# A change to a kernel

A Trainium2 kernel in raw Bass. Each change is traced through the code before it is run; then its result is given, and at the end why.

## The inputs

From the reference program:

~~~python
D_MODEL = 1024
BATCH = 1
SEQ = 1024
DEPTH = 1
DEC_BATCH = 1
DEC_SEQ = 1024
PAST_LEN = 128
MIX_W = D_MODEL
POOL_W = MIX_W // 2
N_POOL = 4
POOL_GROUP = POOL_W // N_POOL
POOL_WINDOWS = (2, 4, 8, 16)
HEAD_DIM = 64
N_HEADS = (MIX_W - POOL_W) // HEAD_DIM
N_KV = 2
GROUP = N_HEADS // N_KV
Q_W = N_HEADS * HEAD_DIM
KV_W = N_KV * HEAD_DIM
IN_W = POOL_W + Q_W + 2 * KV_W
AX_DIM = HEAD_DIM // 2
ROPE_THETA = 10000.0
GRID_W = 64
Q_BLOCK = 128
D_FF = ((8 * D_MODEL // 3 + 255) // 256) * 256
PLE_DIM = 256
EPS = 1e-6
kernel_name = "hybrid_pool_gqa_axial_encoder"
_drawn_inputs = setup_inputs
def setup_inputs(seed: int = 0) -> dict:
    key = jax.random.key(seed)
    ks = jax.random.split(key, 24)
    f32 = jnp.float32
    def nrm(k, shape, scale):
        return jax.random.normal(k, shape, f32) * scale
    def gain(k, shape):
        return 1.0 + 0.05 * jax.random.normal(k, shape, f32)
    return {
        "x_prompt": nrm(ks[0], (BATCH, SEQ, D_MODEL), 1.0),
        "x_sample": nrm(ks[1], (DEC_BATCH, DEC_SEQ, D_MODEL), 1.0),
        "p_prompt": nrm(ks[2], (DEPTH, BATCH, SEQ, PLE_DIM), 1.0),
        "p_sample": nrm(ks[3], (DEPTH, DEC_BATCH, DEC_SEQ, PLE_DIM), 1.0),
        "ln_mix_pre": gain(ks[4], (DEPTH, D_MODEL)),
        "ln_mix_post": gain(ks[5], (DEPTH, D_MODEL)),
        "w_in": nrm(ks[6], (DEPTH, D_MODEL, IN_W), D_MODEL ** -0.5),
        "pool_w": nrm(ks[7], (DEPTH, N_POOL, POOL_GROUP, POOL_GROUP), POOL_GROUP ** -0.5),
        "pool_scale": gain(ks[8], (DEPTH, POOL_W)),
        "q_norm": gain(ks[9], (DEPTH, HEAD_DIM)),
        "k_norm": gain(ks[10], (DEPTH, HEAD_DIM)),
        "w_out": nrm(ks[11], (DEPTH, MIX_W, D_MODEL), MIX_W ** -0.5),
        "ln_ffn_pre": gain(ks[12], (DEPTH, D_MODEL)),
        "ln_ffn_post": gain(ks[13], (DEPTH, D_MODEL)),
        "w_gate": nrm(ks[14], (DEPTH, D_MODEL, D_FF), D_MODEL ** -0.5),
        "w_up": nrm(ks[15], (DEPTH, D_MODEL, D_FF), D_MODEL ** -0.5),
        "w_down": nrm(ks[16], (DEPTH, D_FF, D_MODEL), D_FF ** -0.5),
        "w_ple_proj": nrm(ks[17], (DEPTH, PLE_DIM, D_MODEL), PLE_DIM ** -0.5),
        "w_ple_gate": nrm(ks[18], (DEPTH, D_MODEL, D_MODEL), D_MODEL ** -0.5),
        "b_ple_gate": nrm(ks[19], (DEPTH, D_MODEL), 0.02),
    }
def setup_inputs(seed=0):
    import zlib
    import numpy as np
    out = dict(_drawn_inputs(seed))
    spreads = {}
    factors = {'q_norm': 8.0, 'k_norm': 8.0, 'b_ple_gate': 29.053}
    for name, (base, spread) in spreads.items():
        noise = np.random.default_rng([zlib.crc32(name.encode()), seed]).standard_normal(out[name].shape)
        drawn = base * np.exp(spread * noise) if base else spread * noise
        out[name] = __import__('jax').numpy.asarray(drawn.astype(out[name].dtype))
    for name, factor in factors.items():
        out[name] = (out[name] * factor).astype(out[name].dtype)
    return out
~~~

## The kernel

This version passes the check below. Parts that the changes do not touch are left out, as marked.

~~~python
import itertools
from collections import namedtuple
from contextlib import ExitStack, contextmanager
import numpy as np
import concourse.bass as bass
from concourse import mybir
F32 = mybir.dt.float32
F32R = mybir.dt.float32r
BF16 = mybir.dt.bfloat16
ALU = mybir.AluOpType
ACT = mybir.ActivationFunctionType
AX = mybir.AxisListType
P = 128
D = 1024
SEQ = 1024
NSEQ = 2
KT = D // P
NT = SEQ // P
# ... lines 19 to 28 left out
IN_W = POOL_W + Q_W + 2 * KV_W
GRID_W = 64
ROPE_THETA = 10000.0
DFF = 2816
PLE = 256
EPS = 1e-6
CH = 512
NCH = NSEQ * SEQ // CH
NP = 7
# ... lines 38 to 40 left out
FORM = (0, 2, 1, 4, 5, 3, 6)
NJ = DFF // P // 2
DPART = (3, 3, 3, 2)
DPART0 = (0, 3, 6, 9)
KG = KT // 2
Unit = namedtuple("Unit", "n seq down j part q nk fill")
def ffn_units():
    out = []
    for s in range(NSEQ):
        for j in range(NJ):
            out.append(Unit(len(out), s, False, j, 0, 0, KG, 5 * s))
        for part in range(len(DPART)):
            for q in range(2):
                out.append(Unit(len(out), s, True, 0, part, q, DPART[part], 5 * s + 1 + part))
    return out
UNITS = ffn_units()
NU = len(UNITS)
NST = NU * NP
LASTP = len(DPART) - 1
FIRST_OF = {u.fill: u.n for u in reversed(UNITS)}
NG = NJ
# ... lines 62 to 68 stand in the diff
    counts = [0]
    for u in UNITS:
        counts.append(counts[-1] + (3 if u.down and u.part else 0))
    return counts
POOL_ADDS = pool_add_counts()
def fill_pieces(f):
    nk = UNITS[FIRST_OF[f]].nk
# ... lines 76 to 82 stand in the diff
        POST_SQ = len(USES)
        USES += [("piece", 0)] * KT
        POST_X2 = len(USES)
        USES += [("row", n) for n in range(KT) for _ in range(2)]
# ... lines 87 to 93 stand in the diff
    def by(self, ins, n=1):
        ins.then_inc(self.sem, n)
        self.count += n
    @property
    def value(self):
# ... lines 99 to 110 left out
def misc_schedule():
# ... lines 112 to 121 left out
    return {k: n for n, k in enumerate(order)}
# ... lines 123 to 126 left out
POOL_STEPS = 2 * sum(n + 5 for n in range(NPOOL)) + 2 * (NH - 1) + 2 * (NT // 2)
AB_STEPS = 13
V_STEPS = 138
def encoder_layer(nc, x, p, ident_d, cos_d, sin_d, edge_d, g_mix_pre, g_mix_post, w_in, pool_w,
                  pool_scale, q_norm, k_norm, w_out, g_ffn_pre, g_ffn_post, w_gate, w_up, w_down,
# ... lines 132 to 138 stand in the diff
    with top:
        def sem(name):
            return top.enter_context(nc.semaphore(name))
        def sb(stack, name, shape, dt=F32):
            return stack.enter_context(nc.sbuf_tensor(name, shape, dt))
        ps = top.enter_context(nc.psum_tensor("ps", [P, 8, 512], F32))
# ... lines 145 to 154 left out
        waited = {e: sem(f"waited_{n}") for n, e in enumerate(
# ... lines 156 to 220 left out
        forms = sb(s_d, "forms", [P, 4, KG, P])
# ... lines 222 to 228 left out
        two = ExitStack()
        s_reg = ExitStack()
        reg = sb(s_reg, "reg", [P, KG, NP, 2, CH], F32R)
# ... lines 232 to 246 left out
        yrow = sb(s_ple, "yrow", [P, 2, NT, P])
        xr = sb(s_ple, "xr", [P, 2, SEQ])
        fb = sb(s_ple, "fb", [P, KT, SEQ])
        xb = sb(s_ple, "xb", [P, 2, SEQ])
        sqb = sb(s_ple, "sqb", [P, SEQ])
# ... lines 252 to 258 stand in the diff
        g11 = sb(two, "g11", [P, CH])
        stg = sb(two, "stg", [P, 3, 2 * CH])
        sumsq = sb(two, "sumsq", [P, SEQ])
        s_sum = ExitStack()
        sumhl = sb(s_sum, "sumhl", [P, 2, CH], F32R)
        s_sum.close()
        rnorm = sb(two, "rnorm", [P, SEQ])
        two.close()
        S = {n: sem(n) for n in (
# ... lines 268 to 274 left out
            "xd_in0", "xd_in1", "gains_in", "a_turned", "c_hi", "c_split", "mix_c0", "mix_done",
            "m_sum", "m_root", "mix_read", "x1_ready", "x1_sum", "x1_root", "h2_ready", "x1_turned", "x1_out",
            "h2_turned", "h2_out", "x1_stored", "h2_forms", "h2_st0", "h2_st1",
            "eps_set", "ones_set",
            "raw_w0", "raw_w1", "w_sums", "w_hi", "w_split", "step_done", "op_hi", "op_split",
# ... lines 280 to 305 stand in the diff
            if k < 2 or k >= KT:
                return raw[:, k % 2, 0:(IN_W if k < KT else D)], f"raw_in{k % 2}"
            if k < KT - 3:
                return early[:, k - 2, :], f"strip_in{k}"
            at = (k - KT + 3) * IN_W
            return heads[:].rearrange("p t h d -> p (t h d)")[:, at:at + IN_W], f"strip_in{k}"
# ... lines 312 to 317 left out
        def _(sp):
            def const(dst, src):
                sp.dma_start(dst, src).then_inc(consts_in, 16)
            def rows_in(n, slot):
                sp.dma_start(xs_a[:, slot, :], x[DS(n), :, :].rearrange("t p d -> p (t d)"))\
                    .then_inc(S[f"xa_in{slot}"], 16)
            def strip(k):
                src = w_in[k * P:(k + 1) * P, :] if k < KT else w_out[(k - KT) * P:(k - KT + 1) * P, :]
                dst, name = strip_place(k)
                sp.dma_start(dst, src).then_inc(S[name], 16)
# ... lines 328 to 344 left out
            with sp.Fori(0, NSEQ) as g:
# ... lines 346 to 369 left out
                def store(t, c, o):
                    n = g * NT + t
                    sp.wait_ge(S["x1_out"], n + 1)
                    sp.dma_start(x1t_d[DS(c), :, :, o:o + P].rearrange("c p k n -> p (c k) n"),
                                 x1t[:]).then_inc(S["x1_stored"], 16)
                def store_forms(t):
                    o, b = (t - NT // 2) * P, t % 2
                    sp.wait_ge(S["h2_forms"], g * (NT // 2) + t - NT // 2 + 1)
                    for m, rows in ((0, h2a[:, t - 4, 0:KG]), (5, h2a[:, t - 4, KG:KT]), (3, h2b[:, b, KG:KT]),
                                    (1, forms[:, 0]), (2, forms[:, 1]), (4, forms[:, 2]), (6, forms[:, 3])):
                        sp.dma_start(h2f_d[DS(g), :, m, :, o:o + P].rearrange("g p k n -> p (g k) n"),
                                     rows).then_inc(S[f"h2_st{b}"], 16)
                for t in range(NT):
# ... lines 383 to 386 left out
                    else:
                        rows_in((g * NT + NT + t % 2) % (NSEQ * NT), t % 2)
                    store(t, 2 * g + t // 4, (t % 4) * P)
                    if t > NT // 2:
                        store_forms(t - 1)
                store_forms(NT - 1)
                for k in range(KT - 3):
# ... lines 394 to 414 stand in the diff
                    if kind == "piece":
                        sp.wait_ge(S["stg_free"], PIECES[use - 2])
                    else:
                        sp.wait_ge(S["x2_out"], 16 * (n + 1))
                dst = stg[:, use % 3, 0:src.shape[1] * src.shape[2]]
                sp.dma_start(dst.rearrange("p (k n) -> p k n", n=src.shape[2]), src)\
# ... lines 421 to 446 stand in the diff
                             ev[:, tile]).then_inc(S[f"ev_out{tile}"], 16)
            def norm_in(u, i):
                if 1 <= u.j <= 3 and i in (0, 2, 4) and 3 * (u.j - 1) + i // 2 < KT:
                    n = 3 * (u.j - 1) + i // 2
                    if n == 0:
                        for k in range(3):
                            sp.wait_ge(S[f"ev_out{k}"], 16 * EV_OUT[k][FIRST_OF[5]])
                    stage_in(POST_SQ + n, f_d[0, :, n, :].rearrange("p (t n) -> p t n", t=2))
                if 6 <= u.j <= 9:
                    n = 2 * (u.j - 6) + (i >= 3)
                    if i in (0, 3):
                        stage_in(POST_X2 + 2 * n, f_d[0, :, n, :].rearrange("p (t n) -> p t n", t=2))
                        stage_in(POST_X2 + 2 * n + 1, x1t_d[0:2, :, n, :].rearrange("c p n -> p c n"))
                    if i in (2, 5):
                        sp.wait_ge(S["x2_sum"], n + 1)
                        sp.dma_start(x2_d[0, :, n, :], stg[:, (POST_X2 + 2 * n) % 3, :]).then_inc(S["x2_out"], 16)
            sp.wait_ge(S["x1_stored"], NSEQ * NT * 16)
# ... lines 464 to 473 stand in the diff
                for i in range(NP):
# ... lines 475 to 501 stand in the diff
                            fill_in(f, m)
            u = UNITS[-1]
            f_out(u, 0, "c_end", 0, 1)
            f_out(u, 2, "d_end", KG, 0)
            for k in range(3):
                sp.wait_ge(S[f"ev_out{k}"], 16 * EV_OUT[k][NU])
            sp.wait_ge(S["step_done"], NST)
# ... lines 509 to 565 left out
        def _(pool):
# ... lines 567 to 572 left out
            with repeat(pool, NSEQ, {step: POOL_STEPS}) as g:
                stages[pool] = (g, 0)
                stage_end(pool)
                def windows(job):
# ... lines 577 to 599 left out
                    at = 8 if hf == 0 else 512
# ... lines 601 to 609 left out
                    nc.gpsimd.tensor_tensor(mt_hl[:, 1, :], m[:, 8:520], mt_hl[:, 0, :].bitcast(F32),
                                            ALU.subtract).then_inc(S["m_ready"], 1)
                def add_parts(hc):
                    h, half = hc // 2, hc % 2
                    pool.wait_ge(S["misc_free"], g * NMISC + MISC[("o", hc)] + 1)
                    nc.gpsimd.tensor_tensor(heads[:, 4 * half:4 * half + 4, h, :], oparts[:, 0],
                                            oparts[:, 1], ALU.add).then_inc(S["o_added"], 1)
                def q_split(h, half):
# ... lines 618 to 620 left out
                    rows = heads[:, 4 * half:4 * half + 4, h, :]
                    go(nc.gpsimd.tensor_copy(qh[:, half, :, 0, :].bitcast(F32R), rows))
                    nc.gpsimd.tensor_tensor(qh[:, half, :, 1, :], rows, qh[:, half, :, 0, :],
                                            ALU.subtract).then_inc(S["qh_ready"], 1)
# ... lines 625 to 643 left out
                for t in range(NT // 2, NT):
# ... lines 645 to 649 left out
                    alone(pool)
                    nc.gpsimd.tensor_tensor(forms[:, 2], hi[:, KG:KT], hi[:, 0:KG], ALU.subtract)
                    go(nc.gpsimd.tensor_tensor(forms[:, 0], hi[:, 0:KG], lo[:, 0:KG], ALU.subtract))
                    go(nc.gpsimd.tensor_tensor(forms[:, 1], hi[:, KG:KT], forms[:, 0], ALU.subtract))
                    nc.gpsimd.tensor_tensor(forms[:, 3], lo[:, KG:KT], forms[:, 1], ALU.subtract)\
# ... lines 655 to 675 stand in the diff
                ins.then_inc(S["w_sums"], 1)
            def forms_of(u, which):
                n = NG * u.seq + u.j
                if which == 0:
                    pool.wait_ge(S["ff_done"], 4 * n + 3)
                    ins = nc.gpsimd.tensor_tensor(ev[:, 1, 1], ev[:, 1, 0], ev[:, 2, 0], ALU.subtract)
                elif which == 1:
                    pool.wait_ge(S["t_done"], 4 * n + 1)
                    ins = nc.gpsimd.tensor_tensor(ev[:, 2, 0], ev[:, 2, 0], g11[:], ALU.subtract)
                elif which == 2:
                    pool.wait_ge(S["t_done"], 4 * n + 2)
                    ins = nc.gpsimd.tensor_tensor(ev[:, 2, 1], ev[:, 1, 0], ev[:, 2, 0], ALU.subtract)
                else:
                    pool.wait_ge(S["ff_done"], 4 * n + 4)
                    pool.wait_ge(S["t_done"], 4 * n + 3)
                    ins = nc.gpsimd.tensor_tensor(ev[:, 0, 1], ev[:, 0, 0], ev[:, 2, 1], ALU.subtract)
                ins.then_inc(S["t_done"], 1)
            def add_base(u, which):
                pool.wait_ge(S["b_sum"], u.n + 1)
                t = acc[:, acc_at(u, (0, 2, 3)[which])]
                nc.gpsimd.tensor_tensor(t, t, ev[:, 0], ALU.add).then_inc(S["acc_sum"], 1)
            for which in range(4):
                if which == 3:
                    pool.wait_ge(S["w_split"], 2)
                sums(UNITS[0], which)
            for u in UNITS:
                nxt = UNITS[u.n + 1] if u.n + 1 < NU else None
                for i in range(NP):
# ... lines 704 to 714 left out
                    if not u.down and u.seq == 1 and 6 <= u.j <= 9 and i in (2, 5):
# ... lines 716 to 719 left out
                        nc.gpsimd.tensor_tensor(t, t, r, ALU.add).then_inc(S["x2_sum"], 1)
            for n in range(KT):
                pool.wait_ge(S["x2_scaled"], KT + n + 1)
                pool.wait_ge(S[f"xb_in{n % 2}"], 16 * (n // 2 + 1))
                nc.gpsimd.tensor_tensor(fb[:, n], fb[:, n], xb[:, n % 2], ALU.add).then_inc(S["fx_done"], 1)
        @block.tensor
        def _(pe):
# ... lines 727 to 741 left out
            with pe.Fori(0, NSEQ) as g:
# ... lines 743 to 749 left out
                def first_columns():
                    for k in range(KT):
                        pe.wait_ge(S["strip_split"], g * 16 + k + 1)
                        for out, at, n in ((ps[:, 4, 0:2 * KV_W], POOL_W + Q_W, 2 * KV_W),
# ... lines 754 to 757 left out
                            if k == KT - 1:
                                last.then_inc(S["u_done" if at == 0 else "kv_done"], 1)
# ... lines 760 to 870 left out
                def turn_a(t):
                    n = g * NT + t
                    pe.wait_ge(S["c_split"], n)
                    rows = heads[:, t].rearrange("p h d -> p (h d)")
# ... lines 875 to 892 left out
                def turn_back(t, which):
# ... lines 894 to 900 left out
                    src = (x1, h2)[which]
                    for k in range(KT):
                        last = turn(ps[:, 5 + k // 4, (k % 4) * P:(k % 4 + 1) * P], src[:, k * P:(k + 1) * P])
                    last.then_inc(S[("x1_turned", "h2_turned")[which]], 1)
# ... lines 905 to 921 left out
                turn_x(NT)
                turn_back(NT - 1, 1)
                stage_end(pe)
            def product(u, i):
# ... lines 926 to 932 stand in the diff
                    for k in range(u.nk):
                        for n, (a, e) in enumerate(((0, 0), (0, 1), (1, 0))):
                            last = nc.tensor.matmul(
                                ps[:, 2 * chain + m, :], ring[:, st % 3, a, m, k * P:(k + 1) * P],
                                reg[:, k, i, e, :], start=OPENS[i] and k == 0 and n == 0,
                                stop=k == u.nk - 1 and n == 2, skip_group_check=not OPENS[i])
                last.then_inc(S["step_done"], 1)
            def token_sums(t, src, bank):
                for e in range(2):
                    last = mm(ps[:, bank, :], ones[:], src[:, e, :], e == 0, e == 1)
# ... lines 943 to 1004 left out
            for n, done in enumerate(("a_end", "b_sum", "c_end", "d_end")):
                pe.wait_ge(S[done], NU)
# ... lines 1007 to 1015 left out
        def _(act):
            copy = lambda out, src, **k: nc.scalar.activation(out, src, ACT.Copy, **k)
# ... lines 1018 to 1031 left out
            def turned_hi(n, s):
                act.wait_ge(S["x_turned"], n + 1)
                act.wait_ge(S["q_done"], n + 1)
                copy(ht[:, s, 0].rearrange("p k n -> p (k n)"), pair(0)).then_inc(S["ht_hi"], 1)
# ... lines 1036 to 1038 left out
            with act.Fori(0, NSEQ) as g:
                stages[act] = (g, 0)
                def strip(k):
                    src, landed = strip_place(k)
                    act.wait_ge(S[landed], strips_landed(g, k))
                    if k < KT:
                        ins = copy(win[:, 0, k, :], src, scale=gin[:, k:k + 1])
                    elif k < KT + 4:
                        ins = copy(wout_a[:, 0, k - KT, :], src)
                    else:
                        ins = copy(wout_b[:, 0, k - KT - 4, :], src)
# ... lines 1050 to 1099 left out
                def q_out(h, half):
# ... lines 1101 to 1103 left out
                    copy(qs[:, h % 2, half * 512:(half + 1) * 512], ps[:, 7, :]).then_inc(S["misc_free"], 1)
                def o_out(hc):
# ... lines 1106 to 1108 left out
                    copy(ot[:], ps[:, 6, :]).then_inc(S["o_out"], 1)
# ... lines 1110 to 1158 left out
                def x1_out(t):
                    n = g * NT + t
                    act.wait_ge(S["x1_turned"], n + 1)
                    act.wait_ge(S["x1_stored"], n * 16)
                    copy(x1t[:].rearrange("p k n -> p (k n)"), pair(5)).then_inc(S["x1_out"], 1)
                def h2_out(t):
# ... lines 1165 to 1170 left out
                    at = h2a[:, t] if t < NT // 2 else h2b[:, b]
                    copy(at.rearrange("p k n -> p (k n)"), pair(5)).then_inc(S["h2_out"], 1)
# ... lines 1173 to 1188 left out
                post_b(NT - 1)
                x1_out(NT - 1)
                turned_hi(g * NT + NT, 0)
                h2_out(NT - 1)
                stage_end(act)
# ... lines 1194 to 1202 stand in the diff
            def fill_hi(f, i):
                u = UNITS[FIRST_OF[f]]
                if f:
                    act.wait_ge(S["step_done"], NP * (u.n - 1) + i + 1)
                for n, (k, size) in enumerate(fill_pieces(f)):
                    use = FILL_USE[f] + i * len(fill_pieces(f)) + n
                    act.wait_ge(S[f"stg_in{use % 3}"], 16 * (use // 3 + 1))
                    if f == 5 and k == 2:
                        act.wait_ge(S[("d_sum", "a_end", "c_end", "d_end")[i % 4]], u.n - (1 if i < 4 else 0))
                    copy(reg[:, k:k + size, i, 0, :],
                         stg[:, use % 3, 0:size * CH].rearrange("p (k n) -> p k n", n=CH)).then_inc(S["op_hi"], 1)
            def silu(u, which):
                n = NG * u.seq + u.j
                if which == 0:
                    act.wait_ge(S["step_done"], NP * u.n + 5)
                    if n:
                        act.wait_ge(S["t_done"], 4 * n)
                        act.wait_ge(S["g11_out"], 16 * n)
                    out, src = g11[:], ps[:, 0, :]
                else:
# ... lines 1223 to 1232 stand in the diff
                if 1 <= u.j <= 3 and i in (1, 3, 5) and 3 * (u.j - 1) + i // 2 < KT:
                    use = POST_SQ + 3 * (u.j - 1) + i // 2
                    act.wait_ge(S[f"stg_in{use % 3}"], 16 * (use // 3 + 1))
                    nc.scalar.activation(stg[:, use % 3, :], stg[:, use % 3, :], ACT.Square).then_inc(S["f_sq"], 1)
                if u.j == 5 and i == 0:
# ... lines 1238 to 1240 left out
            for st in range(-4, NST + 1):
                u, i = UNITS[min(max(st, 0) // NP, NU - 1)], st % NP
                inside = 0 <= st < NST
                if inside and i == 2:
                    middle(u)
                if st + 2 < NST and st >= -1:
                    weights_hi(st + 2)
                if st and i == 0:
# ... lines 1249 to 1266 stand in the diff
                b = m % 2
                act.wait_ge(S[f"ple_in{b}"], 32 * (m // 2 + 1))
                if m >= 2:
                    act.wait_ge(S["proj_done"], m - 1)
                copy(gsp[:, b, 0], graw[:, b])
                copy(psp[:, b, 0], praw[:, b]).then_inc(S["g_hi"], 1)
# ... lines 1273 to 1279 left out
            def y_rows(m):
# ... lines 1281 to 1284 left out
                copy(yrow[:, b].rearrange("p t n -> p (t n)"), pair(6)).then_inc(S["y_out"], 1)
            tile_hi(0)
            for k in range(KT):
                use = PLE_USE + k
                act.wait_ge(S[f"stg_in{use % 3}"], 16 * (use // 3 + 1))
                copy(x2r[:, k, 0], stg[:, use % 3, :]).then_inc(S["x2_hi"], 1)
            for m in range(2 * KT):
# ... lines 1292 to 1294 left out
                if m == KT - 1:
                    for k in range(KT):
# ... lines 1297 to 1301 left out
                        copy(x2r[:, k, 0], fb[:, k]).then_inc(S["x2_hi"], 1)
# ... lines 1303 to 1322 left out
        def _(dve):
# ... lines 1324 to 1337 left out
            def head_sums(src, h, done):
                a = tmp_a[:, 0:h, :]
                go(V.tensor_tensor(a, src, src, ALU.mult))
                V.tensor_reduce(small[:, 6:6 + h], a, AX.X, ALU.add).then_inc(done, 1)
            def head_norm_rope(src, h, gain, t, out, rooted, n):
# ... lines 1343 to 1347 left out
                two = lambda ap: ap.rearrange("p h (d e) -> p h d e", e=2)
# ... lines 1349 to 1366 left out
            with repeat(dve, NSEQ, {step: V_STEPS}) as g:
                stages[dve] = (g, 0)
                def strip(k):
                    dve.wait_ge(S["strip_hi"], g * 16 + k + 1)
                    if k < KT:
                        V.scalar_tensor_tensor(out=win[:, 1, k, :], in0=strip_place(k)[0],
                                               scalar=gin[:, k:k + 1], in1=f(win[:, 0, k, :]),
                                               op0=ALU.mult, op1=ALU.subtract).then_inc(S["strip_split"], 1)
# ... lines 1375 to 1431 left out
                for half in range(2):
                    rows = heads[:, 4 * half:4 * half + 4, 0, :]
# ... lines 1434 to 1438 left out
                for s in range(NSTEP):
# ... lines 1440 to 1442 left out
                    for half in range(2):
                        dve.wait_ge(S["p_hi"], 2 * (g * NSTEP + s) + half + 1)
                        at = (slice(None), (s // 4) % 2, slice(None), slice(4 * half, 4 * half + 4),
# ... lines 1446 to 1496 left out
            def weights_lo(st):
                u, i = UNITS[st // NP], st % NP
                dve.wait_ge(S["w_hi"], st + 1)
                V.tensor_tensor(ring_block(u, st, 1), weight_source(u, i), f(ring_block(u, st, 0)),
                                ALU.subtract).then_inc(S["w_split"], 1)
            def fill_lo(fill, i):
                pieces = fill_pieces(fill)
                for n, (k, size) in enumerate(pieces):
                    use = FILL_USE[fill] + i * len(pieces) + n
                    dve.wait_ge(S["op_hi"], FILL_PIECE[fill] + i * len(pieces) + n + 1)
# ... lines 1507 to 1510 left out
                dve.sem_inc(S["op_split"], 1)
            flat = lambda ap: ap.rearrange("p x n -> p (x n)")
            def g_tile(u):
                dve.wait_ge(S["a_mid"], u.n + 1)
                dve.wait_ge(S["step_done"], NP * u.n + 2)
                V.tensor_tensor(flat(ev[:, 0]), flat(ev[:, 0]), pair(2), ALU.add).then_inc(S["b_sum"], 1)
            def c22_middle(u):
                dve.wait_ge(S["step_done"], NP * u.n + 3)
# ... lines 1519 to 1527 left out
                if not u.down or u.part == LASTP:
                    dve.wait_ge(S["ev_out1"], 16 * EV_OUT[1][u.n])
                    dve.wait_ge(S["t_done"], 4 * NG * (u.seq + 1) if u.down else 4 * (NG * u.seq + u.j))
                V.tensor_tensor(flat(out), flat(base), pair(4), ALU.add).then_inc(S["c_mid"], 1)
            def c22_end(u):
                dve.wait_ge(S["step_done"], NP * u.n + 4)
                dve.wait_ge(S["c_mid"], u.n + 1)
                t = acc[:, acc_at(u, 0)] if u.down and u.part < LASTP else ev[:, 1]
                V.tensor_tensor(flat(t), flat(t), pair(6), ALU.add).then_inc(S["d_sum"], 1)
            def c11_end(u):
                dve.wait_ge(S["step_done"], NP * u.n + 5)
# ... lines 1539 to 1544 left out
                V.tensor_tensor(flat(out), flat(t), pair(0), ALU.add).then_inc(S["a_end"], 1)
            def c12_end(u):
                dve.wait_ge(S["step_done"], NP * u.n + 6)
# ... lines 1548 to 1558 left out
                V.tensor_tensor(flat(out), flat(base), pair(4), ALU.add).then_inc(S["c_end"], 1)
            def c21_end(u):
                dve.wait_ge(S["step_done"], NP * u.n + 7)
# ... lines 1562 to 1572 left out
                V.tensor_tensor(flat(out), flat(base), pair(6), ALU.add).then_inc(S["d_end"], 1)
            def gated(u, which):
                n = NG * u.seq + u.j
                dve.wait_ge(S["silu"], 4 * n + which + 1)
                if which == 0:
                    V.tensor_tensor(g11[:], g11[:], ps[:, 1, :], ALU.mult).then_inc(S["ff_done"], 1)
                    dve.wait_ge(S["ff_done"], 4 * n + 1)
                    dve.sem_inc(S["a_end"], 1)
# ... lines 1581 to 1586 stand in the diff
                    .then_inc(S["sum_split"], 1)
            def norm_step(u, i):
                if 1 <= u.j <= 4 and (u.j, i) != (1, 0) and i in (0, 2, 4):
                    n = 3 * (u.j - 1) + i // 2 - 1
                    if n < KT:
                        use = POST_SQ + n
                        dve.wait_ge(S["f_sq"], n + 1)
                        if n == 0:
                            go(V.tensor_copy(sumsq[:], stg[:, use % 3, :]))
# ... lines 1596 to 1606 left out
                if 6 <= u.j <= 9 and i in (1, 4):
                    n = 2 * (u.j - 6) + (i == 4)
                    use = POST_X2 + 2 * n
                    dve.wait_ge(S[f"stg_in{use % 3}"], 16 * (use // 3 + 1))
# ... lines 1611 to 1614 left out
            for st in range(-4, NST + 1):
                u, i = UNITS[min(max(st, 0) // NP, NU - 1)], st % NP
                inside = 0 <= st < NST
                before = UNITS[st // NP - 1] if st > 0 and i == 0 else None
# ... lines 1619 to 1622 left out
                if inside and i == 3:
                    c22_middle(u)
                if inside and i == 4:
                    c22_end(u)
                if inside and i == 5 and u.down and u.part:
                    c11_end(u)
                if inside and i == 6:
                    c12_end(u)
                if st + 2 < NST and st >= -1:
# ... lines 1632 to 1637 stand in the diff
                if inside and not u.down and i == 6:
# ... lines 1639 to 1646 stand in the diff
                b = m % 2
                dve.wait_ge(S["g_hi"], m + 1)
                V.tensor_tensor(gsp[:, b, 1], graw[:, b], f(gsp[:, b, 0]), ALU.subtract)
                V.tensor_tensor(psp[:, b, 1], praw[:, b], f(psp[:, b, 0]), ALU.subtract).then_inc(S["g_split"], 1)
            def tokens_lo(s):
                dve.wait_ge(S["pp_hi"], s + 1)
                for k in range(2):
                    last = V.tensor_tensor(pturn[:, k, 1], pair(2 + 2 * k), f(pturn[:, k, 0]), ALU.subtract)
                last.then_inc(S["pp_split"], 1)
            def y_sum(m):
# ... lines 1657 to 1666 left out
                V.tensor_tensor(t, t, xr[:, n % 2] if s == 0 else fb[:, n], ALU.add).then_inc(S["y_ready"], 1)
            tile_lo(0)
            for k in range(KT):
                use = PLE_USE + k
# ... lines 1671 to 1675 left out
            for m in range(2 * KT):
# ... lines 1677 to 1688 left out
                if m in (2, 3):
                    for k in range(4 * m - 8, 4 * m - 4):
                        dve.wait_ge(S["f_sq"], KT + k + 1)
                        if k == 0:
                            ins = V.tensor_copy(sumsq[:], sqb[:])
                        else:
                            dve.wait_ge(S["sq_done0"], k)
                            ins = V.tensor_tensor(sumsq[:], sumsq[:], sqb[:], ALU.add)
                        ins.then_inc(S["sq_done0"], 1)
                if m == 4:
                    dve.wait_ge(S["sq_done0"], KT)
                    go(V.tensor_copy(plehl[:, :, 0], sumsq[:].rearrange("p (t n) -> p t n", t=2)))
                    V.tensor_tensor(plehl[:, :, 1], sumsq[:].rearrange("p (t n) -> p t n", t=2),
                                    f(plehl[:, :, 0]), ALU.subtract).then_inc(S["sum_split"], 1)
# ... lines 1703 to 1727 left out
def kernel(x_prompt, x_sample, p_prompt, p_sample, ln_mix_pre, ln_mix_post, w_in, pool_w, pool_scale,
# ... lines 1729 to 1734 left out
    rows = lambda a, b, n: np.concatenate([np.asarray(a).reshape(NT, P, n), np.asarray(b).reshape(NT, P, n)])
# ... lines 1736 to 1750 left out
~~~

## The check

Each version is built for the chip and then run in the instruction-level simulator with its race detector on. The run must end, and the outputs must be finite and agree with the reference within bounds. A version can fail by a data race, a semaphore race, a deadlock, NaN or inf, wrong values, a read of memory that it has not written, or a refusal by the build. The simulator fills memory that was never written with NaN and refuses most reads of bytes that still belong to an earlier tile.

## Change 1, to the kernel above

~~~diff
--- before.py
+++ after.py
@@ -62,7 +62,7 @@
 def evict_counts(k):
     counts = [0]
     for u in UNITS:
-        counts.append(counts[-1] + (1 if not u.down else (1, 1, 2)[k] if u.part == LASTP else 0))
+        counts.append(counts[-1] + ((0, 1, 1)[k] if not u.down else (1, 1, 2)[k] if u.part == LASTP else 0))
     return counts
 EV_OUT = tuple(evict_counts(k) for k in range(3))
 def pool_add_counts():
@@ -76,7 +76,7 @@
     return [(k, min(2, nk - k)) for k in range(0, nk, 2)]
 FILL_USE = {}
 USES = []
-for _f in range(10):
+for _f in (0, 5):
     FILL_USE[_f] = len(USES)
     USES += [("piece", 0)] * (NP * len(fill_pieces(_f)))
     if _f == 5:
@@ -87,7 +87,10 @@
 PLE_USE = len(USES)
 USES += [("piece", 0)] * KT
 PIECES = tuple(itertools.accumulate([0] + [kind == "piece" for kind, _ in USES]))
-FILL_PIECE = tuple(itertools.accumulate([0] + [NP * len(fill_pieces(f)) for f in range(10)]))
+FILL_PIECE = {0: 0, 5: NP * len(fill_pieces(0))}
+HI_USES = 5
+def hi_landed(slot, uses):
+    return 16 * len(range(slot, uses, 3))
 class Signal:
     def __init__(self, sem, start=0):
         self.sem, self.base, self.count = sem, start, 0
@@ -132,7 +135,7 @@
                   w_proj, w_pgate, b_pgate, y):
     x1t_d = nc.dram_tensor("x1_turned", (NCH, P, KT, CH), F32, kind="Internal").ap()
     h2f_d = nc.dram_tensor("h2_forms", (NSEQ, P, NP, KG, CH), F32, kind="Internal").ap()
-    fff_d = nc.dram_tensor("ff_forms", (NSEQ, P, NP, NJ, CH), F32, kind="Internal").ap()
+    fff_d = nc.dram_tensor("ff_forms", (NSEQ, P, NP, NJ, 2, CH), F32, kind="Internal").ap()
     f_d = nc.dram_tensor("f_turned", (NSEQ, P, KT, SEQ), F32, kind="Internal").ap()
     x2_d = nc.dram_tensor("x2_turned", (NSEQ, P, KT, SEQ), F32, kind="Internal").ap()
     top = ExitStack()
@@ -252,7 +255,8 @@
         plehl = sb(s_ple, "plehl", [P, 2, 2, CH], F32R)
         s_ple.close()
         sb(two, "reg_all", [P, KG * NP * 2 * CH + 2 * CH])
-        wraw = sb(two, "wraw", [P, 2, 8 * CH])
+        wraw = sb(two, "wraw", [P, 3, 4 * CH])
+        fhi = sb(two, "fhi", [P, 3, 2, CH], F32R)
         ws = sb(two, "ws", [P, 2, 2, CH])
         ring = sb(two, "ring", [P, 3, 2, 2, CH], F32R)
         ev = sb(two, "ev", [P, 3, 2, CH])
@@ -280,26 +284,38 @@
             "stg_in0", "stg_in1", "stg_in2", "stg_free",
             "a_mid", "b_sum", "c_mid", "d_sum", "a_end", "c_end", "d_end", "acc_sum",
             "silu", "ff_done", "t_done", "g11_out", "ev_out0", "ev_out1", "ev_out2",
+            "f_hi", "f_lo", "raw_w2",
             "f_sq", "sum_split", "sum_done", "sum_root", "inv_done", "x2_scaled", "x2_sum", "x2_out",
             "ple_in0", "ple_in1", "xr_in0", "xr_in1", "p_in", "pp_turned", "pp_hi", "pp_split",
             "g_hi", "g_split", "gate_done", "proj_done", "sig_done", "prod_done", "y_ready",
             "y_turned", "y_out", "y_st0", "y_st1", "x2_hi", "x2_split", "x2_free", "fb_in", "xb_in0", "xb_in1",
             "sq_done0", "fx_done",
             "pads_set")}
+        later = {**{f"op_in{i}": ("strip_in" + str(i + 2), 48 if i < 3 else 32) for i in range(6)},
+                 "op_in6": ("xd_in0", 16 * NT), "fhi_out0": ("xd_in1", 16 * NT),
+                 "fhi_out1": ("x1_stored", 16 * NSEQ * NT), "fhi_out2": ("xa_in0", 16 * (NSEQ * (NT // 2) + 1))}
+        def on(name):
+            return S[later[name][0]]
+        def at_least(name, n):
+            return on(name), later[name][1] + n
         DS = lambda i, n=1: bass.ds(i, n)
-        gate_view = lambda b: wraw[:, b].rearrange("p (x h m k n) -> p x h m k n", x=2, h=2, m=2, k=KG)
-        down_view = lambda b: wraw[:, b].rearrange("p (h m k x n) -> p h m k x n", h=2, m=2, k=KG, x=2)
+        half_at = lambda u, m: (2 * u.n + m) % 3
+        gate_view = lambda u, m: wraw[:, half_at(u, m)].rearrange("p (h x k n) -> p h x k n", x=2, h=2, k=KG)
+        down_view = lambda u, m: wraw[:, half_at(u, m)].rearrange("p (h k x n) -> p h k x n", h=2, k=KG, x=2)
         def raw_block(u, nh, m):
             if u.down:
-                return down_view(u.n % 2)[:, nh, m, 0:u.nk].rearrange("p k x n -> p x k n")
-            return gate_view(u.n % 2)[:, :, nh, m]
+                return down_view(u, m)[:, nh, 0:u.nk].rearrange("p k x n -> p x k n")
+            return gate_view(u, m)[:, nh]
         def sum_block(u, which):
             return ws[:, which].rearrange("p x (k n) -> p x k n", n=P)[:, :, 0:u.nk]
         def ring_block(u, st, half):
             return ring[:, st % 3, half].rearrange("p x (k n) -> p x k n", n=P)[:, :, 0:u.nk]
         def weight_source(u, i):
-            return (raw_block(u, 0, 0), sum_block(u, 1), sum_block(u, 0), raw_block(u, 1, 0),
+            return (raw_block(u, 0, 0), sum_block(u, 1), raw_block(u, 1, 0), sum_block(u, 0),
                     raw_block(u, 0, 1), sum_block(u, 1), raw_block(u, 1, 1))[i]
+        def half_landed(u, m):
+            h = 2 * u.n + m
+            return S[f"raw_w{h % 3}"], sum(16 * (2 if UNITS[v // 2].down else 4) for v in range(h % 3, h + 1, 3))
         def acc_at(u, block):
             return 4 * u.q + block
         def strip_place(k):
@@ -394,21 +410,24 @@
                     sp.wait_ge(S[strip_place(k)[1]], (g + 1) * (5 if k < 2 else 1) * 16 + 16)
                     alone(sp)
                 stage_end(sp)
-            def weights_in(u):
-                b = u.n % 2
-                if u.n >= 2:
-                    sp.wait_ge(S["w_split"], NP * (u.n - 1))
+            def weights_in(u, m):
+                if u.n:
+                    before = 2 * u.n + m - 3
+                    if before >= 0:
+                        sp.wait_ge(S["w_split"], NP * (before // 2) + (NP if before % 2 else 3))
+                landed = S[f"raw_w{half_at(u, m)}"]
                 for nh in range(2):
-                    for m in range(2):
-                        if u.down:
-                            r0, c0 = (NJ * m + DPART0[u.part]) * P, (KG * nh + 2 * u.q) * P
-                            rows = w_down[r0:r0 + u.nk * P, c0:c0 + 2 * P].rearrange("(k p) n -> p k n", p=P)
-                            at = down_view(b)[:, nh, m, 0:u.nk].rearrange("p k x n -> p k (x n)")
-                        else:
-                            c0 = (u.j + NJ * nh) * P
-                            rows = (w_gate, w_up)[m][:, c0:c0 + P].rearrange("(k p) n -> p k n", p=P)
-                            at = gate_view(b)[:, m, nh].rearrange("p m k n -> p (m k) n")
-                        sp.dma_start(at, rows).then_inc(S[f"raw_w{b}"], 16)
+                    if u.down:
+                        r0, c0 = (NJ * m + DPART0[u.part]) * P, (KG * nh + 2 * u.q) * P
+                        sp.dma_start(down_view(u, m)[:, nh, 0:u.nk].rearrange("p k x n -> p k (x n)"),
+                                     w_down[r0:r0 + u.nk * P, c0:c0 + 2 * P].rearrange("(k p) n -> p k n", p=P))\
+                            .then_inc(landed, 16)
+                    else:
+                        c0 = (u.j + NJ * nh) * P
+                        for x, w in enumerate((w_gate, w_up)):
+                            sp.dma_start(gate_view(u, m)[:, nh, x],
+                                         w[m * KG * P:(m + 1) * KG * P, c0:c0 + P]
+                                         .rearrange("(k p) n -> p k n", p=P)).then_inc(landed, 16)
             def stage_in(use, src):
                 if use >= 3:
                     kind, n = USES[use - 3]
@@ -421,26 +440,42 @@
                     .then_inc(S[f"stg_in{use % 3}"], 16)
             def fill_in(f, i):
                 s, part = divmod(f, 5)
+                if part:
+                    k0, nk = DPART0[part - 1], DPART[part - 1]
+                    sp.wait_ge(S["step_done"], NP * (FIRST_OF[f] - 1) + i + 1)
+                    sp.dma_start(reg[:, 0:nk, i].rearrange("p k e n -> p k (e n)").bitcast(F32),
+                                 fff_d[s, :, FORM[i], k0:k0 + nk].rearrange("p k e n -> p k (e n)"))\
+                        .then_inc(on(f"op_in{i}"), 16)
+                    return
                 for n, (k, size) in enumerate(fill_pieces(f)):
-                    if part:
-                        k += DPART0[part - 1]
-                    src = (fff_d if part else h2f_d)[s, :, FORM[i], k:k + size, :]
-                    stage_in(FILL_USE[f] + i * len(fill_pieces(f)) + n, src)
+                    stage_in(FILL_USE[f] + i * len(fill_pieces(f)) + n, h2f_d[s, :, FORM[i], k:k + size, :])
             def forms_landed(f):
                 s, part = divmod(f, 5)
                 pairs = DPART0[part - 1] + DPART[part - 1]
-                for k in range(3):
+                for k in (1, 2):
                     sp.wait_ge(S[f"ev_out{k}"], 16 * EV_OUT[k][FIRST_OF[5 * s] + pairs])
                 sp.wait_ge(S["g11_out"], 16 * (NG * s + pairs))
-            def ff_out(u, which):
+                for k in range(3):
+                    sp.wait_ge(*at_least(f"fhi_out{k}", hi_landed(k, HI_USES * (NG * s + pairs))))
+            def ff_rows(u, at, forms, e):
+                return fff_d[u.seq, :, at:at + forms, u.j, e, :]
+            def hi_out(u, r):
                 n = NG * u.seq + u.j
-                if which == 3:
-                    sp.wait_ge(S["ff_done"], 4 * n + 1)
-                    sp.dma_start(fff_d[u.seq, :, FORM[0], u.j, :], g11[:]).then_inc(S["g11_out"], 16)
-                    return
-                sp.wait_ge(S["t_done"], 4 * n + (4, 1, 3)[which])
-                at = (5, 3, 1)[which]
-                sp.dma_start(fff_d[u.seq, :, at:at + 2, u.j, :], ev[:, which]).then_inc(S[f"ev_out{which}"], 16)
+                slot = (HI_USES * n + r) % 3
+                if r < 4:
+                    sp.wait_ge(S["f_hi"], 4 * n + r + 1)
+                else:
+                    sp.wait_ge(S["f_lo"], 4 * n + 4)
+                at, forms, e = ((0, 1, 0), (3, 2, 0), (1, 2, 0), (5, 2, 0), (5, 2, 1))[r]
+                src = fhi[:, slot] if forms == 2 else fhi[:, slot, 0:1]
+                sp.dma_start(ff_rows(u, at, forms, e), src.bitcast(F32)).then_inc(on(f"fhi_out{slot}"), 16)
+            def lo_out(u, r):
+                n = NG * u.seq + u.j
+                sp.wait_ge(S["f_lo"], 4 * n + r + 1)
+                if r == 0:
+                    sp.dma_start(ff_rows(u, 0, 1, 1), g11[:].unsqueeze(1)).then_inc(S["g11_out"], 16)
+                else:
+                    sp.dma_start(ff_rows(u, (0, 3, 1)[r], 2, 1), ev[:, r]).then_inc(S[f"ev_out{r}"], 16)
             def f_out(u, tile, done, row, half):
                 sp.wait_ge(S[done], u.n + 1)
                 sp.dma_start(f_d[u.seq, :, row + 2 * u.q:row + 2 * u.q + 2, half * CH:(half + 1) * CH],
@@ -464,10 +499,11 @@
             for b in range(2):
                 sp.wait_ge(S[f"h2_st{b}"], 32 * NP * NSEQ)
                 sp.wait_ge(S[f"xa_in{b}"], (NSEQ * (NT // 2) + 1) * 16)
-            weights_in(UNITS[0])
+            for m in range(2):
+                weights_in(UNITS[0], m)
             for i in range(2):
                 fill_in(0, i)
-            weights_in(UNITS[1])
+            weights_in(UNITS[1], 0)
             for i in range(2, NP):
                 fill_in(0, i)
             for u in UNITS:
@@ -475,27 +511,31 @@
                     if u.n and i == 0:
                         before = UNITS[u.n - 1]
                         if not before.down:
-                            ff_out(before, 1)
-                            ff_out(before, 2)
+                            for r in range(3):
+                                hi_out(before, r)
+                            lo_out(before, 0)
+                            lo_out(before, 1)
                         elif before.part == LASTP:
                             f_out(before, 0, "c_end", 0, 1)
                     if u.n and i == 1:
                         if not before.down:
-                            ff_out(before, 0)
+                            lo_out(before, 2)
+                            hi_out(before, 3)
+                            hi_out(before, 4)
                         elif before.part == LASTP:
                             f_out(before, 2, "d_end", KG, 0)
                     if u.down and u.part == LASTP and i == 5:
                         f_out(u, 1, "d_sum", KG, 1)
                     if u.down and u.part == LASTP and i == 6:
                         f_out(u, 2, "a_end", 0, 0)
-                    if not u.down and i == 6:
-                        ff_out(u, 3)
+                    if i == 1 and u.n + 1 < NU:
+                        weights_in(UNITS[u.n + 1], 1)
                     if i == 5 and u.n + 2 < NU:
-                        weights_in(UNITS[u.n + 2])
+                        weights_in(UNITS[u.n + 2], 0)
                     if not u.down and u.seq == 1:
                         norm_in(u, i)
                     for f, n in FIRST_OF.items():
-                        m = NP * u.n + i + 5 - NP * n
+                        m = NP * u.n + i + (6 if f % 5 else 5) - NP * n
                         if f and 0 <= m < NP:
                             if m == 0 and f % 5:
                                 forms_landed(f)
@@ -655,21 +695,22 @@
                         .then_inc(S["h2_forms"], 1)
                 stage_end(pool)
             def sums(u, which):
-                b, n = u.n % 2, u.n
+                n = u.n
                 s0, s1 = sum_block(u, 0), sum_block(u, 1)
                 if which == 0:
-                    pool.wait_ge(S[f"raw_w{b}"], 64 * (n // 2 + 1))
+                    pool.wait_ge(*half_landed(u, 0))
                     if n:
-                        pool.wait_ge(S["w_split"], NP * (n - 1) + 3)
-                    ins = nc.gpsimd.tensor_tensor(s0, raw_block(u, 1, 0), raw_block(u, 1, 1), ALU.add)
+                        pool.wait_ge(S["w_split"], NP * (n - 1) + 4)
+                    ins = nc.gpsimd.tensor_tensor(s0, raw_block(u, 0, 0), raw_block(u, 1, 0), ALU.subtract)
                 elif which == 1:
+                    pool.wait_ge(*half_landed(u, 1))
                     if n:
                         pool.wait_ge(S["w_split"], NP * (n - 1) + 6)
                     pool.wait_ge(S["w_sums"], 4 * n + 1)
-                    ins = nc.gpsimd.tensor_tensor(s1, s0, raw_block(u, 0, 0), ALU.subtract)
+                    ins = nc.gpsimd.tensor_tensor(s1, raw_block(u, 1, 1), s0, ALU.subtract)
                 elif which == 2:
-                    ins = nc.gpsimd.tensor_tensor(raw_block(u, 1, 0), raw_block(u, 0, 0), raw_block(u, 1, 0),
-                                                  ALU.subtract)
+                    ins = nc.gpsimd.tensor_tensor(raw_block(u, 1, 0), raw_block(u, 1, 0), raw_block(u, 1, 1),
+                                                  ALU.add)
                 else:
                     pool.wait_ge(S["w_split"], NP * n + 2)
                     ins = nc.gpsimd.tensor_tensor(s1, raw_block(u, 0, 1), s1, ALU.subtract)
@@ -926,7 +967,10 @@
                 st, chain = NP * u.n + i, CHAIN[i]
                 pe.wait_ge(S["w_split"], st + 1)
                 if FIRST_OF[u.fill] == u.n:
-                    pe.wait_ge(S["op_split"], NP * u.fill + i + 1)
+                    if u.down:
+                        pe.wait_ge(*at_least(f"op_in{i}", 16 * (4 * u.seq + u.part + 1)))
+                    else:
+                        pe.wait_ge(S["op_split"], NP * u.seq + i + 1)
                 pe.wait_ge(S[("a_end", "b_sum", "c_end", "d_end", "a_mid", "c_mid", "d_sum")[i]],
                            u.n + (0 if OPENS[i] else 1))
                 for m in range(2):
@@ -1194,9 +1238,9 @@
             def weights_hi(st):
                 u, i = UNITS[st // NP], st % NP
                 if i in (0, 4, 6):
-                    act.wait_ge(S[f"raw_w{u.n % 2}"], 64 * (u.n // 2 + 1))
+                    act.wait_ge(*half_landed(u, i > 0))
                 else:
-                    act.wait_ge(S["w_sums"], 4 * u.n + {1: 2, 2: 1, 3: 3, 5: 4}[i])
+                    act.wait_ge(S["w_sums"], 4 * u.n + {1: 2, 2: 3, 3: 1, 5: 4}[i])
                 if st >= 3:
                     act.wait_ge(S["step_done"], st - 2)
                 copy(ring_block(u, st, 0), weight_source(u, i)).then_inc(S["w_hi"], 1)
@@ -1223,10 +1267,23 @@
                     act.wait_ge(S[("d_sum", "c_end", "d_end")[which - 1]], u.n + 1)
                     out = src = ev[:, (1, 2, 0)[which - 1], 0]
                 nc.scalar.activation(out, src, ACT.Silu).then_inc(S["silu"], 1)
+            def ff_hi(u, r):
+                n = NG * u.seq + u.j
+                use = HI_USES * n + r
+                slot = use % 3
+                act.wait_ge(*at_least(f"fhi_out{slot}", hi_landed(slot, use)))
+                if r == 0:
+                    act.wait_ge(S["ff_done"], 4 * n + 1)
+                    copy(fhi[:, slot, 0], g11[:]).then_inc(S["f_hi"], 1)
+                    return
+                act.wait_ge(S["t_done"], 4 * n + (3, 3, 4)[r - 1])
+                copy(fhi[:, slot].rearrange("p x n -> p (x n)"), ev[:, (1, 2, 0)[r - 1]].rearrange("p x n -> p (x n)"))\
+                    .then_inc(S["f_hi"], 1)
             def middle(u):
                 act.wait_ge(S["step_done"], NP * u.n + 1)
                 act.wait_ge(S["d_end"], u.n)
                 act.wait_ge(S["ev_out0"], 16 * EV_OUT[0][u.n])
+                act.wait_ge(S["f_lo"], 4 * (NG * (u.seq + 1) if u.down else NG * u.seq + u.j))
                 act.wait_ge(S["acc_sum"], POOL_ADDS[u.n])
                 copy(ev[:, 0].rearrange("p x n -> p (x n)"), pair(0)).then_inc(S["a_mid"], 1)
             def norm_step(u, i):
@@ -1249,18 +1306,23 @@
                     before = UNITS[st // NP - 1]
                     if st > 0 and not before.down:
                         silu(before, 3)
+                        ff_hi(before, 1)
+                        ff_hi(before, 2)
+                if inside and u.n and i == 1 and not UNITS[u.n - 1].down:
+                    ff_hi(UNITS[u.n - 1], 3)
                 if inside and not u.down and i == 5:
                     silu(u, 0)
                     silu(u, 1)
                 if inside and not u.down and i == 6:
+                    ff_hi(u, 0)
                     silu(u, 2)
                 if inside and u.down and u.part == 0 and i == 5:
                     act.wait_ge(S["step_done"], NP * u.n + 5)
                     copy(acc[:, acc_at(u, 1)].rearrange("p x n -> p (x n)"), pair(0)).then_inc(S["a_end"], 1)
                 if inside and not u.down and u.seq == 1:
                     norm_step(u, i)
-                for f, n in FIRST_OF.items():
-                    m = st + 4 - NP * n
+                for f in (0, 5):
+                    m = st + 4 - NP * FIRST_OF[f]
                     if 0 <= m < NP:
                         fill_hi(f, m)
             def tile_hi(m):
@@ -1581,6 +1643,23 @@
                 else:
                     t = ev[:, (1, 2, 0)[which - 1]]
                     V.tensor_tensor(t[:, 0], t[:, 0], t[:, 1], ALU.mult).then_inc(S["ff_done"], 1)
+            def ff_lo(u, r):
+                n = NG * u.seq + u.j
+                slot = (HI_USES * n + r) % 3
+                dve.wait_ge(S["f_hi"], 4 * n + r + 1)
+                if r == 0:
+                    dve.wait_ge(S["t_done"], 4 * n + 2)
+                    V.tensor_tensor(g11[:].bitcast(F32R), g11[:], f(fhi[:, slot, 0]), ALU.subtract)\
+                        .then_inc(S["f_lo"], 1)
+                    return
+                src = flat(ev[:, (1, 2, 0)[r - 1]])
+                dve.wait_ge(S["t_done"], 4 * n + (3, 4, 4)[r - 1])
+                out = src.bitcast(F32R)
+                if r == 3:
+                    use = HI_USES * n + 4
+                    dve.wait_ge(*at_least(f"fhi_out{use % 3}", hi_landed(use % 3, use)))
+                    out = flat(fhi[:, use % 3])
+                V.tensor_tensor(out, src, f(flat(fhi[:, slot])), ALU.subtract).then_inc(S["f_lo"], 1)
             def sum_halves(t, out):
                 go(V.tensor_copy(out[:, 0], sumsq[:, t * CH:(t + 1) * CH]))
                 V.tensor_tensor(out[:, 1], sumsq[:, t * CH:(t + 1) * CH], f(out[:, 0]), ALU.subtract)\
@@ -1632,6 +1711,11 @@
                     weights_lo(st + 2)
                 if before and not before.down:
                     gated(before, 3)
+                    ff_lo(before, 0)
+                    ff_lo(before, 1)
+                if inside and u.n and i == 1 and not UNITS[u.n - 1].down:
+                    ff_lo(UNITS[u.n - 1], 2)
+                    ff_lo(UNITS[u.n - 1], 3)
                 if inside and not u.down and i == 5:
                     gated(u, 0)
                     gated(u, 1)
@@ -1639,8 +1723,8 @@
                     gated(u, 2)
                 if inside and not u.down and u.seq == 1:
                     norm_step(u, i)
-                for fill, n in FIRST_OF.items():
-                    m = st + 4 - NP * n
+                for fill in (0, 5):
+                    m = st + 4 - NP * FIRST_OF[fill]
                     if 0 <= m < NP:
                         fill_lo(fill, m)
             def tile_lo(m):
~~~

### Trace

1. Hunks in diff order.
 - `evict_counts`: gate units now count (0,1,1) on ev_out0..2.
 - `USES`, `FILL_USE`, `FILL_PIECE`: only fills 0 and 5 go through `stg`. `HI_USES` and `hi_landed` are new.
 - `fff_d` gains a hi/lo axis of 2.
 - `wraw` becomes three half-unit slots, and `fhi` (three slots, F32R) is new.
 - Semaphores f_hi, f_lo and raw_w2 are new. op_in0..6 and fhi_out0..2 ride on finished semaphores with a base.
 - Views, `weight_source` and `half_landed` are recast for halves.
 - SP: `weights_in(u, m)`, a direct `fill_in` into `reg`, `hi_out`, `lo_out`, and a new loop order.
 - Pool `sums`: a new order of forms.
 - PE: waits on op_in for down units.
 - ACT: `weights_hi`, `ff_hi`, and a new f_lo wait in `middle`.
 - DVE: `ff_lo`, with fills only for 0 and 5.

2. Weight algebra. The old second form was raw10+raw11-raw00. Now `s0` = raw00-raw10 and `s1` = raw11-s0, which is the same value. In-place raw10 becomes raw10+raw11 (the old s0), and the old raw10 form is now s0. `weight_source` puts the sum at index 2 and the difference at index 3, as before. ACT's table `{1: 2, 2: 3, 3: 1, 5: 4}` matches which sum makes each. s0 is last split at index 3, and the wait is `NP * (n - 1) + 4`; s1 is last split at index 5, and the wait is +6. Both agree.

3. Raw slots. Half h uses slot h%3. Unit 1, m=0 is h=2 in a fresh slot, with no wait. Unit 1, m=1 is h=3 in slot 0, where half 0 lived; it waits w_split 3, which covers index 0 and index 2, the only uses of m=0 blocks. Unit 2, m=0 is h=4 in slot 1, where half 1 lived; it waits w_split 7, covering index 6. Counts are 4 DMAs per gate half and 2 per down half, as `half_landed` sums them. The next half of a slot is issued only after the previous one was consumed, so increments of different halves do not mix.

4. Does SP block itself? At (n, i=1) it waits w_split NP*n+3, which needs only unit n's halves. At i=5 it waits NP*n+7, the value the old code waited for. Down fills now start at (n-1, i=1), after the weights line, and piece m waits step_done NP*(n-1)+m+1. Fill 6 is issued at (n, 0), before step (n, 6) needs it. No cycle appears in the printed lines.

5. Reused semaphores. strip_in2..4 receive one load plus two reloads, 48; strips 5..7 have base 32, consistent with one load per sequence. x1_stored 256 and xa_in0 144 equal the totals SP waits for. xd_in's total of 128 rests on omitted lines. Each op_in and fhi_out has one DMA in flight, because the slot or region is reused only after landing.

6. Space. `wraw` falls from 32768 to 24576 bytes and `fhi` adds 12288, so growth is 4096 bytes per partition. The named tensors with reg_all come to 118784+24576+12288+8192+24576+12288+2048+12288+4096+4096 = 223232 bytes; the constants are left out. The old sum, 219136, already exceeds the approximate 208 KiB usable figure, so that figure cannot decide this, and the margin remains open.

7. DMA into `reg` writes a `bitcast(F32)` view from F32 DRAM, so no cast is asked of the SP queue. The bits were rounded on chip by `ff_hi` and `ff_lo`. The merge "p k (e n)" is contiguous on both sides. `forms_landed` covers lo through ev_out1, ev_out2 and g11_out, and covers hi plus the last lo through fhi_out. For fill 1, pairs is 3, and those units' DMAs were issued long before (10, 1). For fill 4 at (16, 1), unit 10's last outputs were issued at (11, 1).

8. `ev` and `g11` reuse. `ff_lo` 0 overwrites g11 after t_done 4n+2, so after Pool's read of g11. `ff_lo` 1 overwrites ev[1] after t_done 4n+3, past the last Pool read of ev[1]. `ff_lo` 2 waits 4n+4, past the read of ev[2,1]. `middle` rewrites ev[0] only after `S["f_lo"]` reaches 4 per earlier gate unit. These close.

9. `fhi` slots for unit n: uses 5n to 5n+4. Each slot has two readers: the outgoing DMA, and for r<4 also DVE's `ff_lo`, which subtracts `fhi[:, slot]`. Of these two readers, the writer `ff_hi` waits directly only for the DMA, through `hi_landed(slot, use)`. What orders it behind the DVE read?
 - Use 5n+5 (next unit, r=0, i=6) overwrites 5n+2, read by `ff_lo` 2. `middle` at i=2 on the same ACT queue waited f_lo 4(n+1). Closed.
 - Uses 5n+6 and 5n+7 likewise.
 - Use 5n+4 is written by DVE's `ff_lo` 3 over 5n+1, read by the earlier `ff_lo` 1 on DVE. That is one in-order engine, with the read issued first.
 - Use 5n+3 (r=3) is written by ACT over use 5n, which `ff_lo` 0 reads. With n=0 both are slot 0.

10. Follow that last pair. ACT at (n+1, i=1) runs `ff_hi(UNITS[u.n - 1], 3)`. Its waits are fhi_out for use 5n and t_done 4n+4. The DMA of use 5n waited only f_hi 4n+1. t_done 4n+4 comes from `forms_of` 3, which waits ff_done 4n+4, raised by `gated(before, 3)`. On DVE the order is
 `gated(before, 3)`, then `ff_lo(before, 0)`, then `ff_lo(before, 1)`.
 So this chain ends one instruction before the read. Nothing in it holds f_lo 4n+1.

11. Is there another path? ACT just before it ran `weights_hi` index 3 of n+1, waiting step_done NP*(n+1)+1. That PE step needs w_split NP*(n+1)+1, made by DVE two steps earlier. `w_sums` index 3 needs only the first sum. The first ACT wait on f_lo is `middle`, at i=2, too late. One indirect path remains: Pool's `sums(nxt, 0)` waits w_split NP*(n+1)+4, which DVE makes after `ff_lo` 0. It would help only if Pool runs that sum before `forms_of(before, 3)`. Pool's placement of both is in omitted lines. The old `middle` at i=2 needed this form stored in DRAM, which favours `forms_of` 3 early, but does not prove it.

12. Where DVE's read is the earlier in time, the data would still be right. Separate engines synchronise only through semaphores, as the Trainium skill's architecture page states, so a detector that follows semaphores would see an ACT write and a DVE read of `fhi` slot 0 with no edge.

13. Weighing: weight forms, raw slots, fills and `ev` reuse close. The space margin and the F32 view of `reg` are lesser doubts. The most likely first failure is the race on `fhi` between `ff_lo` 0 and `ff_hi` 3, expected at the turn from the first to the second gate unit. It rests on the unseen Pool order not supplying the missing edge.

Verdict before the run: it fails with a data race (chance of passing: 40 in 100).

### Result

The version failed with a data race.

~~~text
RaceCondition: Single-core race (core 0)
WRITE(fhi) without proper synchronization with prior op READ(fhi) which is DVE instruction #1049, but this WRITE is only synchronized with DVE instructions through #1048.
Prior Instruction I-19480 : DVE TensorTensor wait:S[t_done]>=2 out=[dt.float32r@g11_set:[[512, 128], [1, 512]]] in=[dt.float32@g11_set:[[512, 128], [1, 512]], dt.float32@fhi_set:[[3072, 128], [1, 512]]] op=AluOpType.subtract  update:S[f_lo]++1
Current Instruction I-15792 : ACT Activation wait:S[t_done]>=4 out=[dt.float32r@fhi_set:[[3072, 128], [1, 1024]]] in=[dt.float32@ev_set:[[3072, 128], [1, 1024]], 0, 1, 0] func=ActivationFunctionType.Copy  update:S[f_hi]++1
~~~

## Trying a fix

Steps 9 to 11 name this pair. DVE #1049, `t_done` >= 2, is `ff_lo` 0; the ACT write, `t_done` >= 4, is `ff_hi` 3 on slot 0. ACT is ordered only through #1048. `ff_hi` must wait for `f_lo` 4n+1; `middle` covers later reuses.

~~~diff
--- before.py
+++ after.py
@@ -1277,4 +1277,6 @@
                     copy(fhi[:, slot, 0], g11[:]).then_inc(S["f_hi"], 1)
                     return
+                if r == 3:
+                    act.wait_ge(S["f_lo"], 4 * n + 1)
                 act.wait_ge(S["t_done"], 4 * n + (3, 3, 4)[r - 1])
                 copy(fhi[:, slot].rearrange("p x n -> p (x n)"), ev[:, (1, 2, 0)[r - 1]].rearrange("p x n -> p (x n)"))\
~~~

Count 4n+1 is raised by the very read of the slot that form 3 overwrites, in every gate unit. That read needs `f_hi` 4n+1, `t_done` 4n+2 and the fourth silu, all issued earlier, so no cycle appears. No space or count changes. The remaining risk is a fault that the early stop hid: the direct loads into `reg`, the borrowed semaphores' bases, or values. A pass is more likely than not. Chance of passing: 72 in 100.

The patched version failed with a data race.

~~~text
RaceCondition: Single-core race (core 0)
WRITE(fhi) without proper synchronization with prior op READ(fhi) which is DVE instruction #1050, but this WRITE is only synchronized with DVE instructions through #1049.
Prior Instruction I-19505 : DVE TensorTensor wait:S[t_done]>=3 out=[dt.float32r@ev_set+1024:[[3072, 128], [1, 1024]]] in=[dt.float32@ev_set+1024:[[3072, 128], [1, 1024]], dt.float32@fhi_set+1024:[[3072, 128], [1, 1024]]] op=AluOpType.subtract  update:S[f_lo]++1
Current Instruction I-19514 : DVE TensorTensor wait:S[x1_stored]>=272 out=[dt.float32r@fhi_set+1024:[[3072, 128], [1, 1024]]] in=[dt.float32@ev_set:[[3072, 128], [1, 1024]], dt.float32@fhi_set:[[3072, 128], [1, 1024]]] op=AluOpType.subtract  update:S[f_lo]++1
~~~

### A second try, on top of the first

The first fault is gone: the first cause held, and the run now reaches a second fault behind it. For n = 0, r = 3, `use` is 4, slot 1, offset 1024. The current instruction, with `x1_stored` >= 272 (base 256 plus one load of 16), is `ff_lo` 3 writing `fhi[:, use % 3]`. The prior one, #1050 with `t_done` >= 3, is `ff_lo` 1 reading that slot. Step 9 closed this pair by queue order, but the check wants a completion even within DVE. The DMA waits only `f_hi` 4n+2, and `t_done` and `f_hi` 4n+4 reach no further than `ff_lo` 0. A wait on `f_lo` 4n+2 before the overwrite supplies it. `HI_USES` 5 over three slots repeats this pair every gate unit; other slot reuses follow `middle`, or the wait added first.

~~~diff
--- before.py
+++ after.py
@@ -1660,4 +1660,5 @@
                 if r == 3:
                     use = HI_USES * n + 4
+                    dve.wait_ge(S["f_lo"], 4 * n + 2)
                     dve.wait_ge(*at_least(f"fhi_out{use % 3}", hi_landed(use % 3, use)))
                     out = flat(fhi[:, use % 3])
~~~

DVE issues the second `f_lo` increment of the unit before this wait, so the wait cannot block itself, and it names the exact read that the message lacks. The in-place writes of `g11` and `ev` already stand behind waits on `t_done` and `f_hi`. Counts and space stay as they are. What remains is a later fault that the stop still hides, in the direct loads of `reg` or in left-out reuses of `ev`. Chance of passing: 74 in 100.

The patched version passed the check.

The pass confirms both waits together; the patched version was not run on a chip. The ACT wait cures the first race. The DVE wait gives the order that the check demands; no run shows that a chip needs it. The first cause says "`middle` covers later reuses"; it does not cover `ff_lo` 3's reuse within one unit. The second try calls the 16 above the base 256 a load; it is one store out of `fhi`, issued by `hi_out`. ACT may no longer write form 3 before `ff_lo` 0 completes; none of the change is undone.

## Why change 1 failed

The deciding rule is the Trainium skill's architecture page: engines run in parallel and are ordered only through semaphores. Before the change `fhi` did not exist; `g11` and `ev` were stored directly, and their reuse was guarded by `g11_out` and `ev_out`. The second rule comes from the second message: the check counts a DVE read as finished for a later DVE write only through a completion. A chip lacks the ACT edge too, so corrupted low parts of form 0 are possible; DVE usually reading first while Pool works is likely, but not run.

The trace in hindsight. The forecast was right. Steps 9 and 10 decided it, with the pair of uses and the remark that the chain "ends one instruction before the read". Step 9 was wrong for the check on one point: it closed the DVE pair by "one in-order engine, with the read issued first", and the second run refused that. Step 11 left open whether Pool runs `sums(nxt, 0)` before `forms_of(before, 3)`, since those lines are left out; the first message shows that no such edge reached ACT. The doubt about space in step 6 is settled, since the version was built and simulated. Step 3 names indices 0 and 2 as the only uses of the m=0 blocks; Pool's `sums` reads them too, but before index 2 is split, so its conclusion holds. Step 5's xd_in total rested on left-out lines. The patched version carries the same weight, fill and `reg` changes, and it passed.

To carry over. When a rotating buffer is read both by an outgoing DMA and by a compute engine, check that the next writer of each slot is ordered after both readers, directly or through other waits; this check asks for a completion even when the writer is on the reading engine. A wait on the DMA, or on an instruction just before the second reader, does not cover that reader unless what it waits for is itself ordered after the read.
